# A change to a kernel

A Trainium2 kernel in raw Bass. Each change is traced through the code before it is run; then its result is given, and at the end why.

## The inputs

From the reference program:

~~~python
D_MODEL = 1024
BATCH = 1
SEQ = 512
DEPTH = 2
CHUNK = 64
LEFT_CHUNKS = 8
BAND_CHUNKS = LEFT_CHUNKS + 1
N_HEADS = 16
HEAD_DIM = D_MODEL // N_HEADS
REL_CLIP = 128
LRU_WIDTH = ((4 * D_MODEL // 3 + 127) // 128) * 128
N_LRU_BLOCKS = 16
LRU_BLOCK = LRU_WIDTH // N_LRU_BLOCKS
LRU_C = 8.0
CONV_WIDTH = 4
D_FF = 4 * D_MODEL
N_A_LAYERS = DEPTH // 2
N_B_LAYERS = DEPTH - N_A_LAYERS
EPS = 1e-6
PLE_DIM = 256
HEAD_DIM_2 = 64
DA_HEADS = 4
DA_V = 2 * HEAD_DIM_2
DA_QK = DA_HEADS * 2 * HEAD_DIM_2
DA_WIDTH = DA_HEADS * DA_V
MLA_HEADS = 8
MLA_NOPE = 64
MLA_ROPE = 32
MLA_V = 64
MLA_Q_RANK = 256
MLA_KV_RANK = 128
MLA_WIDTH = MLA_HEADS * MLA_V
SW_HEADS = 8
SW_KV_HEADS = 2
SW_GROUP = SW_HEADS // SW_KV_HEADS
SW_WINDOW = 128
SW_WIDTH = SW_HEADS * HEAD_DIM_2
N_BRANCHES = 3
REL_BUCKETS = 32
REL_MAX_DIST = 128
BIAS_HEADS = DA_HEADS + SW_HEADS
Q_BLOCK = 128
ROPE_THETA = 10000.0
NEG = -1e30
IN_TOTAL = sum(IN_SIZES)
_drawn_inputs = setup_inputs
def setup_inputs(seed=0):
    out = dict(first_inputs(seed))
    for name, value in second_inputs(seed + 1).items():
        if name != "x":
            out[name + "_2"] = value
    return out
def setup_inputs(seed=0):
    import zlib
    import numpy as np
    out = dict(_drawn_inputs(seed))
    spreads = {}
    factors = {'lru_gate_a_b': 8.0,
     'lru_gate_x_b': 8.0,
     'kv_norm_g': 5.972,
     'kv_ada_b': 7.373,
     'k_norm_g': 8.0,
     'q_norm_g': 8.0,
     'rel_bias': 3.472,
     'rel_bias_2': 2.78,
     'da_lambda_2': 4.979,
     'da_subln_2': 18.399,
     'mla_q_norm_2': 8.0,
     'mla_kv_norm_2': 3.44,
     'sw_sinks_2': 35.405,
     'norm_post_2': 3.658}
    for name, (base, spread) in spreads.items():
        noise = np.random.default_rng([zlib.crc32(name.encode()), seed]).standard_normal(out[name].shape)
        drawn = base * np.exp(spread * noise) if base else spread * noise
        out[name] = __import__('jax').numpy.asarray(drawn.astype(out[name].dtype))
    for name, factor in factors.items():
        out[name] = (out[name] * factor).astype(out[name].dtype)
    return out
~~~

## The kernel

This version passes the check below. Parts that the changes do not touch are left out, as marked.

~~~python
from contextlib import ExitStack, contextmanager
import math
import numpy as np
import concourse.bass as bass
from concourse import mybir
F32 = mybir.dt.float32
F32R = mybir.dt.float32r
I32 = mybir.dt.int32
ALU = mybir.AluOpType
ACT = mybir.ActivationFunctionType
AX = mybir.AxisListType.X
P = 128
T = 512
D = 1024
KD = D // P
NT = T // P
W = 1408
KW = W // P
# ... lines 19 to 23 left out
HD = 64
# ... lines 25 to 68 left out
    def done(self, ins, ev):
        ins.then_inc(self.sem, 1)
        if self.in_loop is None:
            self.total += 1
        else:
            self.local += 1
        self.plan["events"][ev] = (self.name, self.total + self.local, self.in_loop)
def build(nc, io, plan, counted):
    ctx = ExitStack()
    with ctx:
# ... lines 79 to 84 left out
        bh, bl = sb("bh", [P, KW, T], F32R), sb("bl", [P, KW, T], F32R)
        bC, bD, bT = sb("bC", [P, KW, T]), sb("bD", [P, KW, T]), sb("bT", [P, KW, T])
# ... lines 87 to 98 left out
        ps = [ctx.enter_context(nc.psum_tensor(f"ps{b}", [P, T], F32)) for b in range(8)]
        ident, ones, ones64, swap = (cst[:, k, :] for k in range(4))
        SG8, SNG, SSM, SIN = 8, 9, 17, 25
        SC, SLAM, SBA, SBX, SNM, SRS, SES, SRI, SLN, SSQ = 0, 8, 19, 30, 41, 45, 49, 53, 57, 60
# ... lines 103 to 105 left out
        s_bank = [sem(f"s_bank{b}") for b in range(8)]
# ... lines 107 to 132 left out
        def program(L):
# ... lines 134 to 140 left out
            def need(ev, it=None):
                who, value, in_loop = counted["events"].get(ev, ("dve", 1, None))
                if in_loop is not None:
                    value = value + (L.i if it is None else it) * counted["per_iteration"][in_loop]
                e.wait_ge(sems[who], value)
# ... lines 146 to 149 left out
            def split(u0, it, q):
                p, k = place(u0, it, q)
                if act:
                    e.wait_ge(s_raw[p], 16 * (k + 1))
                    e.wait_ge(s_unit, 2 * k + p - 1)
                    e.activation(wh[p][:], raw[p][:], ACT.Copy).then_inc(s_hi, 1)
# ... lines 156 to 204 left out
            def ada_bias(a, n, src=None):
                if isinstance(a, int):
                    dst, bias = mod[:, a:a + n], v("ada_b", a, n)
                else:
                    dst, bias = mod[:, bass.ds(a, n)], vdyn("ada_b", a, n)
# ... lines 210 to 293 left out
            def square(s, k, src, sq, wait):
# ... lines 295 to 325 left out
                    done(e.tensor_copy(part, ps[6][:, 0:NT]), s + "copy")
# ... lines 327 to 407 left out
            def split_second(u):
                p, k = place(u, 0, 0)
                if act:
                    e.wait_ge(s_unit, u - 1)
                    e.activation(wh[p][:, 4:8, :], raw[p][:, 4:8, :], ACT.Copy).then_inc(s_hi, 1)
                if dve:
                    e.wait_ge(s_hi, u + 1)
                    e.tensor_tensor(wl[p][:, 4:8, :], raw[p][:, 4:8, :], wh[p][:, 4:8, :].bitcast(F32), ALU.subtract).then_inc(s_lo, 1)
# ... lines 416 to 549 left out
            if act:
                for q in range(2):
                    e.wait_ge(s_raw[q], 16)
                    e.activation(wh[q][:], raw[q][:], ACT.Copy).then_inc(s_hi, 1)
            if dve:
# ... lines 555 to 557 left out
                for q in range(2):
                    e.wait_ge(s_hi, q + 1)
                    e.tensor_tensor(wl[q][:], raw[q][:], wh[q][:].bitcast(F32), ALU.subtract).then_inc(s_lo, 1)
# ... lines 561 to 631 left out
            def gelu_of(j, n):
# ... lines 633 to 654 left out
                if dve:
                    need(f"A{j}th")
                    e.scalar_tensor_tensor(bC[:, j, :], x2, 1.0, ps[bk][:], ALU.add, ALU.mult).then_inc(s_bank[bk], 1)
# ... lines 658 to 667 left out
            def gates_of(m):
                ba, bx = 4 + m % 2, 6 + m % 2
                t1, t2, th, q = bS[:, 1, :], bS[:, 2, :], bS[:, 3, :], bA[:, m % 4, :]
                nsp, twice = sm[:, SLAM + m:SLAM + m + 1], nsp2[:, m:m + 1]
# ... lines 672 to 702 left out
            def rounded(m):
# ... lines 704 to 706 left out
                if dve:
                    need(f"Y{m}hi")
                    done(e.tensor_tensor(bl[:, m, :], bC[:, m, :], bh[:, m, :].bitcast(F32), ALU.subtract), f"Y{m}lo")
# ... lines 710 to 779 left out
            for j in range(KW):
                if pe:
                    p, k = place(u0, 0, j)
                    e.wait_ge(s_lo, 2 * k + p + 1)
                    for blk in range(UB):
# ... lines 785 to 790 left out
                        mm = mm3(ps[bk][:], p, blk, bh[:, kt, :], bl[:, kt, :], kt == 0, kt == KW - 1)
# ... lines 792 to 841 left out
            def mlp(s, g2, ada0, nxt, between, early=None):
# ... lines 843 to 846 left out
                for c in range(N_FF):
                    for n in range(2 * KD):
# ... lines 849 to 857 left out
                        elif not up:
                            unit_pe(u0, 0, i, [(bk, used, *FULL, (bh, bl))], before=by_tile(ev) if n == KD else None)
# ... lines 860 to 882 left out
                        if up:
                            if act:
# ... lines 885 to 890 left out
                                done(e.activation(bh[:, n, :], bS[:, 2 + q, :], ACT.Copy), f"{ev}hi{n}")
# ... lines 892 to 911 left out
                        if dve and up:
                            need(f"{ev}hi{n}")
                            done(e.tensor_tensor(bl[:, n, :], bS[:, 2 + q, :], bh[:, n, :].bitcast(F32), ALU.subtract), f"{ev}lo{n}")
# ... lines 915 to 919 left out
            def norm_mod(s, n, src_cols, gain, region, fresh=None):
                sh, sc = src_cols
                mod_gain(s, n, sc, gain)
# ... lines 923 to 929 left out
            def copy_out(bank, used, dst):
                if act:
                    e.activation(dst, ps[bank][:], ACT.Copy).then_inc(s_bank[bank], 1)
            def copied(bank, used):
                e.wait_ge(s_bank[bank], used + 2)
            def turn_tile(s, bank, used, src, ready):
                if pe:
                    ready()
                    e.wait_ge(s_bank[bank], used + 1)
                    for i in range(NT):
                        mm = e.transpose(ps[bank][:, P * i:P * i + P], src(i), ident)
# ... lines 941 to 944 left out
            def pair_steps(s, steps, sc, pt):
# ... lines 946 to 951 left out
                def scores(n):
                    st = steps[n]
                    if pe:
                        st["ready"]()
                        for m in range(2):
                            if n:
                                need(f"{s}{n - 1}st{m}")
                            done(e.matmul(ps[2 + m][:, 0:st["nk"]], st["q"][m], st["k"][m], start=True, stop=True), f"{s}{n}sc{m}")
                def maximum(n):
                    st = steps[n]
                    if dve:
                        for m in range(2):
                            need(f"{s}{n}sc{m}")
                            if n >= 2:
                                need(f"{s}{n - 2}t{m}")
                            x = sc(n, m)[:, 0:st["nk"]]
                            done(e.scalar_tensor_tensor(x, ps[2 + m][:, 0:st["nk"]], st["scale"][m], st["bias"][m], ALU.mult, ALU.add), f"{s}{n}st{m}")
                            need(f"{s}{n}st{m}")
                            done(e.tensor_reduce(nm(n, m), x, AX, ALU.max, negate=True), f"{s}{n}mx{m}")
                def exponential(n, m):
                    if act:
                        need(f"{s}{n}mx{m}")
                        x = sc(n, m)[:, 0:steps[n]["nk"]]
                        done(e.activation(x, x, ACT.Exp, bias=nm(n, m), accum_out=rs(n, m)), f"{s}{n}ex{m}")
                def scaled(n, m):
                    if dve:
# ... lines 978 to 980 left out
                        x = sc(n, m)[:, 0:steps[n]["nk"]]
                        done(e.tensor_scalar(x, x, ri(n, m), None, ALU.mult), f"{s}{n}nr{m}")
                def turn(n):
                    if pe:
                        for m in range(2):
# ... lines 986 to 989 left out
                            for b in range(steps[n]["nk"] // P):
                                mm = e.transpose(ps[bank][:, at + P * b:at + P * b + P], sc(n, m)[:, P * b:P * b + P], ident)
                            done(mm, f"{s}{n}t{m}")
                def turned(n, m):
                    if act:
                        if n >= 2:
                            need(f"{s}{n - 2}pv")
                        if whole(n):
                            if m:
                                need(f"{s}{n}t1")
                                done(e.activation(pt(n, 0)[:, 0:2 * steps[n]["nk"]], ps[4 + n % 2][:, 0:2 * steps[n]["nk"]], ACT.Copy), f"{s}{n}pt1")
                        else:
                            need(f"{s}{n}t{m}")
                            done(e.activation(pt(n, m)[:, 0:steps[n]["nk"]], ps[4 + m][:, 0:steps[n]["nk"]], ACT.Copy), f"{s}{n}pt{m}")
                def values(n):
                    st = steps[n]
                    if pe:
# ... lines 1007 to 1010 left out
                        for b in range(st["nk"] // P):
                            for m in range(2):
                                x = pt(n, 0)[:, m * st["nk"]:(m + 1) * st["nk"]] if whole(n) else pt(n, m)
                                mm = e.matmul(ps[6 + n // NT % 2][HD * m:HD * m + HD, at:at + P], st["v"][m][b], x[:, P * b:P * b + P],
# ... lines 1015 to 1017 left out
            if dve:
                need(f"M0{N_FF - 1}mod1")
                done(e.tensor_scalar(sm[:, SG8:SG8 + 1], v("q_g"), HD ** -0.5, None, ALU.mult), "q_g8")
# ... lines 1021 to 1027 left out
            def key_scale(j):
                if dve:
# ... lines 1030 to 1033 left out
                    done(e.scalar_tensor_tensor(bC[:, j, :], bC[:, j, :], v("k_g"), roots(j), ALU.mult, ALU.mult), f"K{j}")
            def query_norm(k):
                if dve and k >= 3:
                    need(f"Qlo{k - 3}")
                normed_tile("Q", k, hk, q_gain, q_shift, bh, q_y)
                if k:
                    put_lo("Q", k - 1, q_y, q_shift, bh, bl)
            def head_sums(j):
# ... lines 1042 to 1046 left out
                if act:
                    need(f"K{j}sum")
                    done(e.activation(roots(j), ps[4 + j % 2][:], ACT.Sqrt, scale=1.0 / HD, bias=v("eps")), f"K{j}root")
            def query_sums(j):
                r = crow[:, 512 + 8 * j:520 + 8 * j]
                if pe:
                    e.wait_ge(s_bank[j % 4], BK[j % 4] + 1)
                    need(f"QP{j - 2}root" if j > 1 else f"K{6 + j}root")
                    for t in range(NT):
                        mm = e.matmul(ps[4 + j % 2][:, 2 * t:2 * t + 2], squares(j)[:, P * t:P * t + P], cst[:, 2, 0:P:HD],
                                      start=True, stop=True)
                    done(mm, f"QP{j}sum")
                if act:
                    need(f"QP{j}sum")
                    done(e.activation(r, ps[4 + j % 2][:, 0:2 * NT], ACT.Sqrt, scale=1.0 / HD, bias=v("eps")), f"QP{j}root")
# ... lines 1062 to 1066 left out
            for j in range(KD):
# ... lines 1068 to 1080 left out
                if act:
                    done(e.activation(bC[:, j, :], ps[bk][:], ACT.Copy), f"K{j}out")
# ... lines 1083 to 1094 left out
            put_lo("Q", KD - 1, q_y, q_shift, bh, bl)
            U[0] += KD
            u0 = U[0]
            for j in range(KD):
                bk = j % 4
                unit_pe(u0, 0, j, [(bk, BK[bk], *FULL, (bh, bl))], before=by_tile("Q") if j == 0 else None)
# ... lines 1101 to 1103 left out
                if act:
                    done(e.activation(bT[:, j, :], ps[bk][:], ACT.Copy, scale=sm[:, SG8:SG8 + 1]), f"QP{j}out")
# ... lines 1106 to 1116 left out
            raw_v, v_tok = bC[:, 8, :], lambda j: bC[:, 9 + j % 2, :].rearrange("p (i f) -> p i f", i=NT)
# ... lines 1118 to 1137 left out
            def out_high(j):
                if act:
                    need(f"A{4 * j + 3}pv")
                    done(e.activation(bh[:, j, :], ps[6 + j % 2][:], ACT.Copy), f"Ohi{j}")
            def out_low(j):
                if dve:
                    need(f"Ohi{j}")
                    done(e.tensor_tensor(bl[:, j, :], ps[6 + j % 2][:], bh[:, j, :].bitcast(F32), ALU.subtract), f"Olo{j}")
# ... lines 1146 to 1149 left out
            for n in range(N):
                j, i = n // NT, n % NT
                nk = P * (i + 1)
                steps.append(dict(
                    q=[bT[HD * m:HD * m + HD, j, P * i:P * i + P] for m in range(2)],
                    k=[bC[HD * m:HD * m + HD, j, 0:nk] for m in range(2)], nk=nk,
                    ready=(lambda j=j: first_step(j)) if i == 0 else (lambda: None),
                    scale=[r_q(j, i, m) for m in range(2)], bias=[bS[:, 2 * (j % 2) + m, T - nk:T] for m in range(2)],
                    v=[[v_tok(j)[:, b, HD * m:HD * m + HD] for b in range(i + 1)] for m in range(2)]))
# ... lines 1159 to 1169 left out
            def pair_tiles(q, tiles):
                if pe:
# ... lines 1172 to 1175 left out
                    for kt in tiles:
                        need(f"Ohi{kt}")
                        need(f"Olo{kt}")
                        mm = mm3(ps[q][:], p, kt, bh[:, kt, :], bl[:, kt, :], kt == 0, kt == KD - 1)
# ... lines 1180 to 1235 left out
            for n in range(KD):
                bk, used, end = n % 4, b[n % 4] + n // 4, n >= KD - 2
                if n in (2, 3):
                    after_pair(u0 + n, bk, used, "O", n % 2, bh, bl)
                elif n > 1:
                    unit_pe(u0, 0, n, [(bk, used, *FULL, (bh, bl))])
# ... lines 1242 to 1261 left out
            R = slice(0, P)
            cos_t, sin_t, t0, t1 = bA[R, 0, :], bA[R, 1, :], bA[R, 2, :], bA[R, 3, :]
            def rotary_table(c, n):
# ... lines 1265 to 1287 left out
                if dve and (c, n) == (1, 4):
# ... lines 1289 to 1293 left out
                    done(e.tensor_tensor(cos_t, cos_t, t0, ALU.subtract), "R7")
# ... lines 1295 to 1329 left out
            class Unit:
                def __init__(self, kind, name, dst=None, wait=None, k=0, gates=None, first=False, last=False, ready=None):
                    self.kind, self.name, self.dst, self.wait = kind, name, dst, wait
                    self.k, self.gates, self.first, self.last, self.ready = k, gates, first, last, ready
                    self.u, self.at = 0, []
            last_add = [None]
            def unit_half(it, part):
# ... lines 1337 to 1340 left out
                elif it.kind == "sum":
                    it.at.append(grab())
                if pe:
# ... lines 1344 to 1347 left out
                    if it.kind == "sum":
                        e.wait_ge(s_bank[bank], used + 1)
                        for kt in range(4):
                            o = it.dst + kt
                            if part == 0 and it.ready:
                                need(f"{it.ready}hi{kt}")
                                need(f"{it.ready}lo{kt}")
                            mm = mm3(ps[bank][:], p, 4 * part + kt, bh[:, o, :], bl[:, o, :], kt == 0, kt == 3)
                        if part == 0:
                            done(mm, it.name + "half")
                    else:
                        if part == 0:
                            e.wait_ge(s_bank[bank], used + 1)
                        for kt in range(KD // 2 * part, KD // 2 * (part + 1)):
                            if it.ready:
                                need(f"{it.ready}hi{kt}")
                                need(f"{it.ready}lo{kt}")
                            mm = mm3(ps[bank][:], p, kt, xh[:, kt, :], xl[:, kt, :], kt == 0, kt == KD - 1)
                    if part:
                        mm.then_inc(s_unit, 1)
            def out_of(it, m=0):
                bank, used = it.at[m]
                e.wait_ge(s_bank[bank], used + 2)
            def sum_out(it, m):
                bank, used = it.at[m]
                g, y = it.gates[m], bT[:, it.k + m, :]
                if dve:
                    if m == 0:
                        need(it.name + "half")
                    else:
                        unit_read(it.u, 0, 0)
                    out_of(g)
                    if last_add[0]:
                        need(last_add[0])
                    e.scalar_tensor_tensor(y if it.first else bT[:, 10, :], g.dst, 1.0, ps[bank][:], ALU.add, ALU.mult)\
# ... lines 1383 to 1387 left out
            def unit_out(it, sums_first=0, low_later=False):
                for m in range(sums_first) if it.kind == "sum" else ():
                    sum_out(it, m)
                bank, used = it.at[0]
                src = ps[bank][:]
                if act:
                    unit_read(it.u, 0, 0)
                    if it.wait:
                        it.wait()
                if it.kind == "copy" and act:
# ... lines 1398 to 1403 stand in the diff
                    if dve:
                        need(it.name + "th")
                        e.scalar_tensor_tensor(it.dst, bD[:, 10, :], 1.0, src, ALU.add, ALU.mult).then_inc(s_bank[bank], 1)
                if it.kind == "low":
                    if act:
                        done(e.activation(bC[:, 7 + it.k, :], src, ACT.Square), it.name + "sq")
                        done(e.activation(bh[:, 8 + it.k, :], src, ACT.Copy, scale=it.dst), it.name + "hi")
                    if dve:
                        need(it.name + "hi")
                        e.scalar_tensor_tensor(bl[:, 8 + it.k, :], src, it.dst, bh[:, 8 + it.k, :].bitcast(F32),
                                               ALU.mult, ALU.subtract).then_inc(s_bank[bank], 1)
                if act or not low_later:
                    split(it.u + 2, 0, 0)
                for m in range(sums_first, 2) if it.kind == "sum" else ():
                    sum_out(it, m)
                for m in range(2) if it.last else ():
                    y, at = bT[:, it.k + m, :], Y_AT[it.k + m]
                    if act:
                        need(f"{it.name}y{m}")
                        done(e.activation(bh[:, at, :], y, ACT.Copy, scale=0.5), f"{it.last}hi{it.k + m}")
                    if dve:
                        need(f"{it.last}hi{it.k + m}")
                        done(e.scalar_tensor_tensor(bl[:, at, :], y, 0.5, bh[:, at, :].bitcast(F32), ALU.mult, ALU.subtract),
# ... lines 1427 to 1439 left out
                    unit_half(it, part)
                unit_out(it, 2 if it.last else 1)
            Y_AT = [4, 5, 6, 7, 8, 9, 10, 0]
            def da_pair(s, q, k, bias, v_rows, sc, pt, o_rows):
                nm, rs, ri = (lambda n, m, c=c: sm[:, c + 2 * (n % 4) + m:c + 2 * (n % 4) + m + 1] for c in (SNG, SSM, SIN))
                nk = lambda n: P * (n % NT + 1)
                def scores(n):
                    if pe:
                        i = n % NT
# ... lines 1449 to 1457 stand in the diff
                            need(f"{s}{n}sc{m}")
                            if n >= 2:
                                need(f"{s}{n - 2}w" if m else f"{s}{n - 2}t")
                            x = sc(n, m)[:, 0:nk(n)]
                            done(e.scalar_tensor_tensor(x, ps[2 + m][:, 0:nk(n)], HD ** -0.5, bias(n // NT)[:, T - nk(n):T],
                                                        ALU.mult, ALU.add), f"{s}{n}st{m}")
                            need(f"{s}{n}st{m}")
                            done(e.tensor_reduce(nm(n, m), x, AX, ALU.max, negate=True), f"{s}{n}mx{m}")
                def exponentials(n):
                    if act:
                        for m in range(2):
                            need(f"{s}{n}mx{m}")
                            x = sc(n, m)[:, 0:nk(n)]
                            done(e.activation(x, x, ACT.Exp, bias=nm(n, m), accum_out=rs(n, m)), f"{s}{n}ex{m}")
                def combine(n):
                    if dve:
# ... lines 1474 to 1481 left out
                        x = sc(n, 0)[:, 0:nk(n)]
                        done(e.scalar_tensor_tensor(x, sc(n, 1)[:, 0:nk(n)], cf, x, ALU.mult, ALU.add), f"{s}{n}w")
                def turn(n):
                    if pe:
# ... lines 1486 to 1488 left out
                        for b in range(n % NT + 1):
                            mm = e.transpose(ps[4 + n % 2][:, P * b:P * b + P], sc(n, 0)[:, P * b:P * b + P], ident)
                        done(mm, f"{s}{n}t")
                def turned(n):
                    if act:
# ... lines 1494 to 1496 left out
                        done(e.activation(pt(n)[:, 0:nk(n)], ps[4 + n % 2][:, 0:nk(n)], ACT.Copy), f"{s}{n}pt")
# ... lines 1498 to 1517 left out
            def low_pair(s, steps, sc, pt):
# ... lines 1519 to 1525 left out
                def row(n, m):
                    nk = steps[n]["nk"]
                    return sc(n, 0)[:, nk * m:nk * m + nk] if whole(n) else sc(n, m)[:, 0:nk]
                def scores(n):
                    st = steps[n]
                    if pe:
                        st["ready"]()
# ... lines 1533 to 1536 left out
                        for m in range(2):
                            mm = e.matmul(out[m], st["q"][m], st["k"][m], start=True, stop=not st["low"])
                            if not st["low"]:
                                done(mm, f"{s}{n}sc{m}")
                        for m in range(2) if st["low"] else ():
                            done(e.matmul(out[m], st["qr"][m], st["kr"][m], start=False, stop=True), f"{s}{n}sc{m}")
                def maximum(n):
# ... lines 1544 to 1546 left out
                    for m in range(2):
                        need(f"{s}{n}sc{m}")
# ... lines 1549 to 1553 left out
                        else:
# ... lines 1555 to 1557 left out
                            done(e.scalar_tensor_tensor(row(n, m), x, HD ** -0.5, st["bias"][m], ALU.mult, ALU.add), f"{s}{n}st{m}")
# ... lines 1559 to 1561 left out
                    else:
                        need(f"{s}{n}st1")
                        x = sc(n, 0)[:, 0:2 * nk].rearrange("p (m k) -> p m k", m=2)
# ... lines 1565 to 1604 left out
                def turned(n):
                    if act:
# ... lines 1607 to 1609 left out
                        if whole(n):
                            need(f"{s}{n}t1")
                            done(e.activation(pt(n, 0)[:, 0:2 * nk], ps[4 + n % 2][:, 0:2 * nk], ACT.Copy), f"{s}{n}pt1")
                        else:
                            for m in range(2):
                                need(f"{s}{n}t{m}")
                                done(e.activation(pt(n, m)[:, 0:nk], ps[4 + m][:, 0:nk], ACT.Copy), f"{s}{n}pt{m}")
                def values(n):
                    st = steps[n]
                    if pe:
# ... lines 1620 to 1624 left out
                        for b in range(st["nk"] // P):
                            for m in range(2):
                                x = pt(n, 0)[:, m * st["nk"]:(m + 1) * st["nk"]] if whole(n) else pt(n, m)
                                mm = e.matmul(ps[6 + n // NT % 2][HD * m:HD * m + HD, at:at + P], st["v"][m][b], x[:, P * b:P * b + P],
# ... lines 1629 to 1631 left out
            def gated_turn(s, t, rows_, ready, z, at, scale):
                bank, used = grab()
                if pe:
                    ready()
# ... lines 1636 to 1642 left out
                if act:
                    e.wait_ge(s_bank[bank], used + 2)
                    done(e.activation(bh[:, at, :], z, ACT.Copy), f"{s}hi{t}")
            def gated(s, t, p, z):
# ... lines 1647 to 1649 left out
                if act:
                    need(f"{p}{t}y")
                    done(e.activation(bh[:, Z_AT[t], :], z, ACT.Copy), f"{s}hi{t % 4}")
                gated_low(s, t % 4, z, Z_AT[t])
            Z_AT = [4, 5, 6, 7, 0, 1, 2, 3]
            def gated_low(s, t, z, at):
                if dve:
                    need(f"{s}hi{t}")
                    done(e.tensor_tensor(bl[:, at, :], z, bh[:, at, :].bitcast(F32), ALU.subtract), f"{s}lo{t}")
            def gates_and_sums(name, base, tiles, ready, first=False, last=False):
                g, sums = [], []
                for m in range(KD):
                    earlier = [x for x in g if x.dst is tiles[m]]
                    by = sums[g.index(earlier[-1]) // 2] if earlier else None
                    wait = (lambda by=by, c=g.index(earlier[-1]) % 2: out_of(by, c)) if by else None
                    g.append(Unit("gate", f"{name}g{m}", tiles[m], wait))
                    if m % 2:
                        sums.append(Unit("sum", f"{name}s{m - 1}", base, None, k=m - 1, gates=g[m - 1:m + 1], first=first,
                                         last=last, ready=ready if m == 1 else None))
# ... lines 1669 to 1672 left out
            for l in range(2):
# ... lines 1674 to 1676 left out
                ah, al = (bh, bl) if l else (xh, xl)
                NB[0] += 1
                def value_tile(kt):
                    if pe:
# ... lines 1681 to 1686 left out
                        for t in range(NT):
                            r = slice(P * t, P * t + P)
# ... lines 1689 to 1724 left out
                if dve:
                    dl = crow[:, 256 * l:256 * l + 256].rearrange("p (a d) -> p a d", a=4)
                    need(f"{n}nlo{KD - 1}")
                    for m in range(2):
                        done(e.tensor_tensor(bD[:, 10, HD * m:HD * m + HD], dl[:, 2 * m, :], dl[:, 2 * m + 1, :], ALU.mult), n + "l0")
                    need(n + "l0")
                    for m in range(2):
                        done(e.tensor_reduce(sm[:, SLN + m:SLN + m + 1], bD[:, 10, HD * m:HD * m + HD], AX, ALU.add), n + "l1")
# ... lines 1733 to 1735 left out
                if dve:
                    need(n + "l2")
                    done(e.tensor_tensor(sm[:, SLN + 2:SLN + 3], sm[:, SLN + 1:SLN + 2], sm[:, SLN:SLN + 1], ALU.subtract), n + "l3")
                    need(n + "l3")
                    done(e.tensor_scalar(sm[:, SLN + 2:SLN + 3], sm[:, SLN + 2:SLN + 3], lam_init, None, ALU.subtract), n + "l4")
                    done(e.tensor_scalar(col(C_SUB), v("subln", l), 0.5 * (1.0 - lam_init), None, ALU.mult), n + "sub")
                    need(n + "l4")
                    need(n + "sub")
                if act:
                    need(f"{n}nlo{KD - 1}")
                    e.dma_start(bT[:, 4:8, :], io["da_bias"]).then_inc(s_bias, 16)
# ... lines 1747 to 1753 stand in the diff
                    s, dq, dk, lambda t: bT[:, 4 + t, :], lambda t, b: bT[:, b, P * t:P * t + P],
                    lambda k, m: bD[:, 2 * (k % 2) + m, :], lambda k: bD[:, 4 + k % 2, :], da_rows)
# ... lines 1756 to 1762 stand in the diff
                    whole_unit(it)
                low = [Unit("low", f"{n}bq{k}", v("mq_g", 2 * l + k), k=k) for k in range(2)]
                low += [Unit("low", f"{n}bkv", v("mkv_g", l), k=2)]
                rope_key = Unit("copy", f"{n}bkr", bC[:, 10, :])
                halves, state = halves_of([it for t in range(1, 4) for it in heads[t] + silu[t:t + 1]] + low + [rope_key]), [0]
                plan = [2, 2, 1, 1] * 3 + [2, 2, 2, 2] + [0, 0, 0]
                if dve:
                    e.wait_ge(s_bias, 16 * NB[0])
                sums_at = []
                def low_sums(s):
                    bank, used = grab()
                    sums_at.extend((bank, used))
                    if pe:
                        out_of(low[2])
                        e.wait_ge(s_bank[bank], used + 1)
                        for t in range(NT):
                            r = slice(P * t, P * t + P)
                            for k in range(2):
                                e.matmul(ps[bank][:, t:t + 1], bC[:, 7 + k, r], ones[:, 0:1], start=k == 0, stop=k == 1)
                            mm = e.matmul(ps[bank][:, NT + t:NT + t + 1], bC[:, 9, r], ones[:, 0:1], start=True, stop=True)
# ... lines 1783 to 1792 left out
                        need(s + "inv")
                        done(e.tensor_scalar(col(C_RQ, NT), col(C_RQ, NT), MLA_QK ** -0.5, None, ALU.mult), s + "rqs")
                for k in range(-1, N + 2):
                    if 0 <= k - 2 < N:
                        results(k - 2)
                    if 0 <= k < N:
                        combine(k)
                    if dve and k == N - 1:
                        split(rope_key.u + 2, 0, 0)
                    if k + 1 < N:
                        if pe and (k + 1) % NT == 0:
                            for it in heads[(k + 1) // NT]:
                                out_of(it)
                        scores(k + 1)
                        maximum(k + 1)
                    outs = fill(halves, plan[k + 1], state)
                    if k + 1 < N:
                        exponentials(k + 1)
                    if k == N - 1:
                        low_sums(n + "B")
                    if 0 <= k < N:
                        turn(k)
                    for it in outs:
                        unit_out(it, low_later=it is rope_key)
                    if 0 <= k < N:
                        turned(k)
# ... lines 1819 to 1830 left out
                qn, kn, qr, vt = ((lambda t, b=b, at=at: b[:, at + t, :]) for b, at in ((bC, 0), (bD, 0), (bC, 8), (bC, 4)))
                if pe:
                    out_of(rope_key)
                rotate(s + "kr", bC[:, 10, :], kr, tmp)
# ... lines 1835 to 1841 left out
                def low_rank(blks, name, bank, used):
# ... lines 1843 to 1845 left out
                    for c, (blk, src) in enumerate(blks):
                        mm = mm3(ps[bank][:], p, blk, bh[:, src, :], bl[:, src, :], c == 0, c == len(blks) - 1)
# ... lines 1848 to 1854 left out
                for t in range(4):
# ... lines 1856 to 1858 left out
                    if act:
# ... lines 1860 to 1863 left out
                        e.activation(qn(t), ps[bank][:], ACT.Copy).then_inc(s_bank[bank], 1)
# ... lines 1865 to 1873 left out
                if act:
                    need(s + "spread")
                    e.activation(bA[:, 2, :], ps[bank][:], ACT.Copy).then_inc(s_bank[bank], 1)
                if dve:
                    e.wait_ge(s_bank[bank], used + 2)
                for r in range(2):
# ... lines 1880 to 1882 left out
                    if act:
                        need(f"{s}qr{r}")
                        e.activation(raw_rope(r), ps[bank][:], ACT.Copy).then_inc(s_bank[bank], 1)
# ... lines 1886 to 1906 left out
                for t in range(NT):
                    bank, used = grab()
                    if pe:
# ... lines 1910 to 1912 left out
                        r = slice(P * t, P * t + P)
                        whk = wh[p][:, 0:4, :].rearrange("p a b -> p (a b)")
                        wlk = wl[p][:, 0:4, :].rearrange("p a b -> p (a b)")
                        e.matmul(ps[bank][:], bh[:, 10, r], wlk, start=True, stop=False)
                        e.matmul(ps[bank][:], bl[:, 10, r], whk, start=False, stop=False)
                        mm = e.matmul(ps[bank][:], bh[:, 10, r], whk, start=False, stop=True)
# ... lines 1919 to 1922 left out
                    if act:
# ... lines 1924 to 1929 left out
                        e.activation(vt(t), ps[bank][:], ACT.Copy, scale=col(C_RK + t)).then_inc(s_bank[bank], 1)
# ... lines 1931 to 1940 left out
                z_of = lambda t: (bA[:, 2, :], bC[:, 10, :])[t % 2]
                sw_q = lambda t: bC[:, 2 + t % 2, :]
                sw_bias = lambda t: bC[:, 8 + t % 2, :]
                sw_k, sw_raw, sw_v = bC[:, 0, :], bC[:, 1, :], by_block(bD[:, 2, :])
# ... lines 1945 to 1955 left out
                for k in range(N):
                    t, i = k // NT, k % NT
                    if k < NM:
                        r = [slice(HD * m, HD * m + HD) for m in range(2)]
                        rr = [slice(HD * m + 32 * (t % 2), HD * m + 32 * (t % 2) + 32) for m in range(2)]
                        nk = P * (i + 1)
                        steps.append(dict(
                            low=True, sink=None, nk=nk, scale=col(C_RQ + i), ready=low_ready if k == 0 else nothing, values=nothing,
                            q=[qn(t)[r[m], P * i:P * i + P] for m in range(2)], k=[kn(t)[r[m], 0:nk] for m in range(2)],
                            qr=[qr(t // 2)[rr[m], P * i:P * i + P] for m in range(2)], kr=[kr[rr[m], 0:nk] for m in range(2)],
                            v=[[vt(b)[:, HD * (2 * t + m):HD * (2 * t + m) + HD] for b in range(i + 1)] for m in range(2)]))
                    else:
# ... lines 1968 to 1970 left out
                        r = [slice(HD * m, HD * m + HD) for m in range(2)]
                        sink = [crow[:, C_NEG + 8 * l + t:C_NEG + 8 * l + t + 5:4],
                                vec[:, VEC["sinks"] + 8 * l + t:VEC["sinks"] + 8 * l + t + 5:4]]
                        steps.append(dict(
                            low=False, sink=sink, nk=nk,
                            ready=(lambda t=t: [out_of(units[x]) for x in ((f"q{t}", "k") if t == 0 else (f"q{t}",))]) if i == 0 else nothing,
# ... lines 1977 to 1984 left out
                th = [bC[:, 4 + m, :] for m in range(4)] + [bT[:, 8, :], bT[:, 9, :]]
                gC, sC = gates_and_sums(n + "H", 0, th + th[:2], n + "Mc", last=n + "Y")
                gC[4].wait, gC[5].wait = (lambda: out_of(sB[3], 0)), (lambda: out_of(sB[3], 1))
                bz = [Unit("silu", f"{n}bz{t}", z_of(t)) for t in range(4)]
                cz = [Unit("silu", f"{n}cz{t}", z_of(t)) for t in range(4)]
                units["k"] = Unit("copy", f"{n}ck", sw_k, lambda: need(f"{s}3sc1"))
                units["v"] = Unit("copy", f"{n}cv", sw_raw, lambda: need(f"{s}7sc1"))
                for t in range(4):
                    units[f"q{t}"] = Unit("copy", f"{n}cq{t}", sw_q(t), lambda t=t: need(f"{s}{(11, 15, 19, 23)[t]}sc1"))
# ... lines 1994 to 2049 left out
                for m in range(KD):
                    bk, used, end = m % 4, b[m % 4] + m // 4, m >= KD - 2
                    for part, x in ((0, 0), (0, 1), (1, 0), (1, 1)) if pe and m == 0 else ((0, bk), (1, bk)) if pe and m > 1 else ():
# ... lines 2053 to 2056 left out
                        for kt in range(4 * part, 4 * part + 4):
# ... lines 2058 to 2061 left out
                            mm = mm3(ps[x][:], p, kt, bh[:, at, :], bl[:, at, :], kt == 0, kt == KD - 1)
# ... lines 2063 to 2068 left out
                    if act:
                        e.activation(bC[:, m, :], ps[bk][:], ACT.Copy).then_inc(s_bank[bk], 1)
                    square(s + "z", m, bC[:, m, :], zsq(m), lambda: e.wait_ge(s_bank[bk], used + 2))
# ... lines 2072 to 2074 left out
                    if m == 1:
                        if dve:
                            e.wait_ge(s_aux, 32 + 16 * l)
                        for k in range(2):
                            if act:
                                e.wait_ge(s_aux, 32 + 16 * l)
                                done(e.activation(bh[:, 1 + k, :], bD[:, k, :], ACT.Copy), f"{n}phi{k}")
                            if dve:
                                need(f"{n}phi{k}")
                                done(e.tensor_tensor(bl[:, 1 + k, :], bD[:, k, :], bh[:, 1 + k, :].bitcast(F32), ALU.subtract),
# ... lines 2085 to 2090 left out
                def side(i):
# ... lines 2092 to 2098 left out
                    for kt in range(2):
                        mm = mm3(ps[m][:], p, 2 * m + kt, bh[:, 1 + kt, :], bl[:, 1 + kt, :], kt == 0, kt == 1)
# ... lines 2101 to 2107 left out
                def side_out(i):
                    q, m = i // 4, i % 4
                    if act:
# ... lines 2111 to 2114 left out
                        e.activation(bT[:, i, :], ps[m][:], ACT.Copy).then_inc(s_bank[m], 1)
                for i in range(2):
                    side_out(i)
                for i in range(KD):
# ... lines 2119 to 2124 left out
                    if dve:
                        done(e.scalar_tensor_tensor(bC[:, i, :], bC[:, i, :], v("post_g", 8 * l + i), ps[7][:],
                                                    ALU.mult, ALU.mult), f"{s}n{i}")
                        need(f"{s}n{i}")
                        done(e.tensor_tensor(h[:, i, :], h[:, i, :], bC[:, i, :], ALU.add), f"{n}xy{i}")
                    if act:
                        need(f"{n}xy{i}")
                        done(e.activation(xh[:, i, :], h[:, i, :], ACT.Copy), f"{n}xhi{i}")
                    if pool and i < KD - 1:
                        need(f"{n}xhi{i}")
                        done(e.tensor_tensor(xl[:, i, :], h[:, i, :], xh[:, i, :].bitcast(F32), ALU.subtract), f"{n}xlo{i}")
# ... lines 2136 to 2148 left out
                for m in range(KD):
# ... lines 2150 to 2188 left out
                    if l == 0:
                        early = (lambda k: v("pre_g", 8 + k), bh, bl)
# ... lines 2191 to 2220 left out
def _stream(a):
# ... lines 2222 to 2231 left out
    def cols(n, width=P):
        return slice(n, n + width)
# ... lines 2234 to 2266 left out
    heads = [np.r_[HD * t:HD * (t + 1), HD * (t + 4):HD * (t + 5)] for t in range(4)]
    for l in range(2):
# ... lines 2269 to 2273 left out
        def head_cols(at, width, hs):
            return np.concatenate([np.arange(at + width * g, at + width * g + HD) for g in hs])
        wa, wb, wc = a["w_br_a_2"][l], a["w_br_b_2"][l], a["w_br_c_2"][l][np.concatenate(heads)]
# ... lines 2277 to 2280 left out
        for t in range(4):
            for name in ("aq", "ak", "az"):
# ... lines 2283 to 2288 left out
        for r in range(2):
            for k in range(2):
                block(w_q, P * k, np.concatenate([np.arange(MLA_QK * g + HD, MLA_QK * (g + 1)) for g in (4 * r, 4 * r + 2, 4 * r + 1, 4 * r + 3)]))
        for t in range(4):
            block(w_kv, 0, head_cols(0, P, (2 * t, 2 * t + 1)))
        for t in range(4):
            block(w_kv, 0, head_cols(HD, P, (2 * t, 2 * t + 1)))
# ... lines 2296 to 2300 left out
        sw_q = lambda t: column(w, o["cq"] + heads[t])
        sw_z = lambda t: column(w, o["cz"] + heads[t])
# ... lines 2303 to 2386 left out
def kernel(**inputs):
# ... lines 2388 to 2400 left out
    cst[:HD, 2, :HD] = 1.0
    cst[HD:, 2, HD:] = 1.0
# ... lines 2403 to 2413 left out
    for _ in range(2):
        nc = bacc.Bacc("TRN2", target_bir_lowering=False, num_devices=1)
        io = {k: nc.dram_tensor(f"in_{k}", x.shape, mybir.dt.from_np(x.dtype), kind="ExternalInput").ap()
              for k, x in ins.items()}
        io["out"] = nc.dram_tensor("out", (P, KD, T), F32, kind="ExternalOutput").ap()
# ... lines 2419 to 2425 left out
~~~

## The check

Each version is built for the chip and then run in the instruction-level simulator with its race detector on. The run must end, and the outputs must be finite and agree with the reference within bounds. A version can fail by a data race, a semaphore race, a deadlock, NaN or inf, wrong values, a read of memory that it has not written, or a refusal by the build. The simulator fills memory that was never written with NaN and refuses most reads of bytes that still belong to an earlier tile.

## Change 1, to the kernel above

~~~diff
--- before.py
+++ after.py
@@ -1398,6 +1398,32 @@
                     e.activation(it.dst, src, ACT.Copy).then_inc(s_bank[bank], 1)
                 if it.kind == "gate" and act:
                     e.activation(it.dst, src, ACT.Tanh, scale=0.5).then_inc(s_bank[bank], 1)
+                lower, upper = slice(0, HD), slice(HD, P)
+                if it.kind == "query":
+                    q0, q1 = it.dst
+                    if act:
+                        e.activation(q0[lower, :], src[lower, :], ACT.Copy)
+                        done(e.activation(q1[upper, :], src[upper, :], ACT.Copy), it.name + "hi")
+                    if dve:
+                        need(it.name + "hi")
+                        e.tensor_tensor(q0[upper, :], src[lower, :], q0[lower, :].bitcast(F32), ALU.subtract)
+                        e.tensor_tensor(q1[lower, :], src[upper, :], q1[upper, :].bitcast(F32), ALU.subtract)\
+                         .then_inc(s_bank[bank], 1)
+                if it.kind == "key":
+                    (kh0, kh1), (kl0, kl1) = it.dst
+                    if act:
+                        e.activation(kh0[lower, :], src[lower, :], ACT.Copy)
+                        done(e.activation(kh1[upper, :], src[upper, :], ACT.Copy), it.name + "hi")
+                        e.activation(kh0[upper, :], src[lower, :], ACT.Copy)
+                        done(e.activation(kh1[lower, :], src[upper, :], ACT.Copy), it.name + "twice")
+                    if dve:
+                        need(it.name + "hi")
+                        e.tensor_tensor(kl0[lower, :], src[lower, :], kh0[lower, :].bitcast(F32), ALU.subtract)
+                        e.tensor_tensor(kl1[upper, :], src[upper, :], kh1[upper, :].bitcast(F32), ALU.subtract)
+                        e.tensor_tensor(kl0[upper, :], src[lower, :], kh0[lower, :].bitcast(F32), ALU.subtract)
+                        need(it.name + "twice")
+                        e.tensor_tensor(kl1[lower, :], src[upper, :], kh1[upper, :].bitcast(F32), ALU.subtract)\
+                         .then_inc(s_bank[bank], 1)
                 if it.kind == "silu":
                     if act:
                         done(e.activation(bD[:, 10, :], src, ACT.Tanh, scale=0.5), it.name + "th")
@@ -1449,9 +1475,9 @@
                         for m in range(2):
                             if n:
                                 need(f"{s}{n - 1}st{m}")
-                            r = slice(HD * m, HD * m + HD)
-                            done(e.matmul(ps[2 + m][:, 0:nk(n)], q(n // NT)[r, P * i:P * i + P], k(n // NT)[r, 0:nk(n)],
-                                          start=True, stop=True), f"{s}{n}sc{m}")
+                            x, (kh, kl) = q(n // NT)[m][:, P * i:P * i + P], k(n // NT)
+                            e.matmul(ps[2 + m][:, 0:nk(n)], x, kh[m][:, 0:nk(n)], start=True, stop=False)
+                            done(e.matmul(ps[2 + m][:, 0:nk(n)], x, kl[m][:, 0:nk(n)], start=False, stop=True), f"{s}{n}sc{m}")
                 def maximum(n):
                     if dve:
                         for m in range(2):
@@ -1747,7 +1773,10 @@
                 for t in range(NT):
                     if act:
                         done(e.activation(bT[:, t, :], ps[2 + t][:], ACT.Copy, scale=sm[:, t:t + 1]), f"{n}v{t}")
-                dq, dk = (lambda t: bC[:, t % 2, :]), (lambda t: bC[:, 2 + t % 2, :])
+                def dq(t):
+                    return [bh[:, 4 * (t % 2) + m, :] for m in range(2)]
+                def dk(t):
+                    return [[x[:, 4 * (t % 2) + 2 + m, :] for m in range(2)] for x in (bh, bl)]
                 da_rows = lambda t: bD[:, 6 + t, :].rearrange("p (i f) -> p i f", i=NT)
                 s = n + "D"
                 scores, maximum, exponentials, combine, turn, turned, values, results = da_pair(
@@ -1756,7 +1785,7 @@
                 N = 4 * NT
                 def scored(t):
                     return (lambda: need(f"{s}{4 * t - 5}sc1")) if t > 1 else None
-                heads = [[Unit("copy", f"{n}aq{t}", dq(t), scored(t), ready=n + "n" if t == 0 else None), Unit("copy", f"{n}ak{t}", dk(t), scored(t))] for t in range(4)]
+                heads = [[Unit("query", f"{n}aq{t}", dq(t), scored(t), ready=n + "n" if t == 0 else None), Unit("key", f"{n}ak{t}", dk(t), scored(t))] for t in range(4)]
                 silu = [Unit("silu", f"{n}az{t}", bS[:, t, :]) for t in range(4)]
                 banks(NARROW)
                 for it in heads[0] + silu[:1]:
~~~

### Trace

1. The diff, hunk by hunk.
- Hunk 1 adds unit kinds "query" and "key" in `unit_out`. ScalarE and VectorE read `ps[bank]` and write partition halves of `bh`/`bl` slices. New events are `hi` and `twice`, and VectorE now increments `s_bank[bank]`.
- Hunk 2 replaces the K=64 fp32 score matmul with two K=128 float32r matmuls into `ps[2 + m]`, with the event `sc{m}` on the second.
- Hunk 3 moves `dq(t)` to `bh` columns 4(t%2)+m and `dk(t)` to `bh` and `bl` columns 4(t%2)+2+m.
- Hunk 4 changes the kinds of the `aq` and `ak` units.

2. Arithmetic. After a "query" unit, `q0` holds hi(map 0) on partitions 0-63 and lo(map 0) on 64-127. `q1` holds lo(map 1) on 0-63 and hi(map 1) on 64-127. `kh0` and `kl0` hold map 0's key hi and lo on both halves, and `kh1`, `kl1` the same for map 1. The matmul `x, kh[m]` contracts 128 rows and gives (qhi+qlo)·khi; the second adds (qhi+qlo)·klo. The sum is the full product. Every half of the six slices is written: 2+2 writes for the query, 4+4 for the key. No unwritten half reaches the PE.

3. Operands. `bh` and `bl` are F32R, so both matmul operands share a dtype. Each VectorE subtract has one PSUM input and one SBUF input, which start on the same partition (`src[lower]` with `q0[lower]`, `src[upper]` with `kh1[upper]`). The outputs shifted by 64 partitions (`q0[upper]` from `src[lower]`, `kh0[upper]` on ScalarE) start at quadrant boundaries 0 or 64. The Trainium skill, "VectorE: DVE Perf Modes", restricts start partitions between two SBUF inputs, and these instructions have only one. Whether the builder refuses shifted outputs is not settled by printed lines.

4. Accumulation. For each m, `start=True` is followed directly by `start=False` on the same bank 2+m and columns 0:nk, with nk = 128, 256, 384, 512. The wait `need(f"{s}{n - 1}st{m}")` still stands before the first matmul. Matmuls finish in program order, so `sc{m}` on the second covers both.

5. Bank counts. "copy" incremented `s_bank[bank]` once from ScalarE. The new kinds increment it once from VectorE. `out_of` waits for `used + 2` and the count is unchanged. In "query", VectorE reads the bank only after `hi`, the last ScalarE read, so the two engines do not overlap there.

6. Two engines on one bank in "key". ScalarE issues four reads of `src`: lower, upper (`hi`), lower again, upper again (`twice`). VectorE waits `need(it.name + "hi")` and then reads `src[lower]`, `src[upper]`, `src[lower]` before it reaches `need(it.name + "twice")`. ScalarE's third instruction `e.activation(kh0[upper, :], src[lower, :], ACT.Copy)` reads partitions 0-63 of the bank, and nothing holds it against VectorE's first subtract on the same partitions. The Trainium skill, "PSUM — Partial Sum Buffer", states that two engines on the same bank and quadrant collide, read against read included. The suspicion stays open: on the chip this is a collision hazard, from the first key unit `ak0`. The `twice` wait only protects the bank's release.

7. Who else owns `bh`/`bl` columns 0-7 during this phase? The line `ah, al = (bh, bl) if l else (xh, xl)` gives layer l=1 its operand in `bh`, `bl`, and `early = (lambda k: v("pre_g", 8 + k), bh, bl)` at `l == 0` writes it there, eight tiles for KD = 8. The use of `ah` inside `value_tile` is left out. The unit matmuls read `xh[:, kt, :], xl[:, kt, :]` and wait on `{it.ready}hi{kt}`, `lo{kt}` with ready `n + "n"`. The first write to `bh[:, 0, :]` by unit `aq0` follows `unit_read`, so it follows PE work issued after `value_tile` and after `nlo7`. ScalarE also passes `need(f"{n}nlo{KD - 1}")` and the `v{t}` copies first. That order covers PE and the norm readers as far as printed. For l=0 the earlier readers of `bh`/`bl` on PE are matmuls, ordered the same way.

8. Slot reuse over t. t=0 uses `bh` 0,1 (q), `bh` 2,3 and `bl` 2,3 (k). t=1 uses 4,5 and 6,7. t=2 returns to 0-3, t=3 to 4-7. `scored(2)` needs `D3sc1` and `scored(3)` needs `D7sc1`, the last score steps of heads 0 and 1. ScalarE takes this wait through `it.wait()`. VectorE inherits it through `need(hi)`, since `hi` completes after ScalarE's wait. The write-after-read on PE is closed by those lines.

9. The read-after-write towards PE. Before `scores(k + 1)` at k+1 = 0, 4, 8, 12, PE runs `out_of(it)` for both units of the head, which waits on the increment of VectorE's last subtract. For "key", that instruction follows `need(twice)`, so all four ScalarE writes are done. The three earlier VectorE writes carry no increment and are covered by being earlier on the in-order queue than the incrementing one. The same holds for `q0[lower]` and `kh0[lower]`, written by ScalarE one instruction before `hi`.

10. Same-engine neighbours. VectorE's subtracts read only ScalarE-written halves (`kh0[lower]`, `kh1[upper]`, `q0[lower]`, `q1[upper]`) and write disjoint halves. ScalarE's third and fourth writes go to `kh0[upper]` and `kh1[lower]`, which VectorE does not read. The low units use `bh`/`bl` columns 8-10, outside 0-7.

11. Later writers of columns 0-7. `gated_turn` and `gated_low` write `bh[:, at, :]` and `bl[:, at, :]`, and branch A's sums take a base column. These writes previously had no score matmul to wait for in those columns. They follow `results`, which depends on exponentials and so on `sc1` of the step concerned. Head 3 reads columns 4-7 until step 15, and head 2 reads 0-3 until step 11. Where branch A's gated outputs are placed and issued is left out, after the loop; no printed line puts one inside the loop.

12. Deadlock. VectorE now waits on `hi` and `twice` inside `unit_out`, after `maximum(k + 1)` and before `combine(k + 1)`. ScalarE reaches those copies after `exponentials(k + 1)`, `unit_read` and `it.wait()`, which need only earlier PE work and VectorE's `mx`. `split(it.u + 2, 0, 0)` follows on both engines as before. No cycle forms.

13. Weighing. Values, counts, slot reuse and waits towards PE close on printed lines. The one open fault is step 6: ScalarE's reads three and four of the key bank are unordered against VectorE's first three reads of the same quadrants, on every key unit. The check counts a PSUM bank conflict as a data race. The pair is read against read, so a detector that only tracks writes could let it through, which leaves a real chance of a pass. The forecast is a data race at the first "key" unit.

Verdict before the run: it fails with a data race (chance of passing: 40 in 100).

### Result

The version failed with a data race.

~~~text
PsumBankConflict: PSUM bank conflict (core 0): DVE READ(ps1) and the earlier Activation READ(ps1) both use PSUM bank 1, partitions 0-31, and nothing orders them: the earlier instruction is Activation instruction #961 and engine DVE is only synchronized with Activation instructions through #960.
Prior Instruction I-15693 : ACT Activation out=[dt.float32r@bh_set+361472:[[5632, 64], [1, 512]]] in=[dt.float32@ps1_set:[[512, 64], [1, 512]], 0, 1, 0] func=ActivationFunctionType.Copy 
Current Instruction I-20065 : DVE TensorTensor wait:S[lane_act]>=532 out=[dt.float32r@bl_set+1024:[[5632, 64], [1, 512]]] in=[dt.float32@ps1_set:[[512, 64], [1, 512]], dt.float32@bh_set+1024:[[5632, 64], [1, 512]]] op=AluOpType.subtract 
~~~

## Trying a fix

Step 6 found it: Activation #961 is `kh0[upper, :]` from `src[lower, :]` on ps1; DVE's first subtract, to `kl0[lower, :]`, waits only for `hi`, #960. DVE must wait for `twice` before all four subtracts. The query branch has no ScalarE read after its `hi`.

~~~diff
--- before.py
+++ after.py
@@ -1418,9 +1418,8 @@
                         done(e.activation(kh1[lower, :], src[upper, :], ACT.Copy), it.name + "twice")
                     if dve:
-                        need(it.name + "hi")
+                        need(it.name + "twice")
                         e.tensor_tensor(kl0[lower, :], src[lower, :], kh0[lower, :].bitcast(F32), ALU.subtract)
                         e.tensor_tensor(kl1[upper, :], src[upper, :], kh1[upper, :].bitcast(F32), ALU.subtract)
                         e.tensor_tensor(kl0[upper, :], src[lower, :], kh0[lower, :].bitcast(F32), ALU.subtract)
-                        need(it.name + "twice")
                         e.tensor_tensor(kl1[lower, :], src[upper, :], kh1[upper, :].bitcast(F32), ALU.subtract)\
                          .then_inc(s_bank[bank], 1)
~~~

`twice` is on the last of ScalarE's four in-order reads of the bank, so every VectorE read follows them all. The bank is still released once, and ScalarE needs nothing from these subtracts before `twice`, so no cycle or count change arises. The remaining risk is a later owner of `bh` or `bl` columns 0-7 in left-out lines, which the first conflict could have hidden. A pass is the likelier result. Chance of passing: 82 in 100.

The patched version passed the check.

The run confirms that `twice` orders the key unit's bank reads; it was not run on a chip. The patch cures the fault and keeps the whole change. It gives up VectorE's overlap with ScalarE's last two reads. "DVE must wait for `twice` before all four subtracts" is too strong: the first reads only partitions 0-63, so it needs ScalarE's third read, not the fourth, which reads 64-127.

## Why change 1 failed

The rule comes from the Trainium skill, "PSUM — Partial Sum Buffer": two engines on one bank and quadrant collide, reads against reads included. By that page, if the reads overlap in time, a chip would end the run with status 1004 and the colliding reads would mostly return wrong data (not run). Before the change `ak` was a "copy" unit: ScalarE alone read its bank, once, and that read released it.

The trace in hindsight. Step 6 decided it. One clause there is false: "The `twice` wait only protects the bank's release". It also orders VectorE's fourth subtract, a read of `src[upper]`, after ScalarE's fourth read, and puts ScalarE's writes before PE's `out_of`.

The first result settles step 13's doubt: the detector reports read against read. The build also accepted outputs shifted by 64 partitions, the doubt of step 3. Steps 7 and 11 rested on left-out lines about who owns `bh`/`bl`; the patched version keeps columns 0-7 and passed, which clears them in the simulator. No second fault showed.

To carry over. When two engines access one PSUM bank, check that every pair of their accesses that shares a quadrant is ordered, one way or the other, reads against reads included. A wait for the write that an instruction consumes does not cover the other engine's later accesses to that bank.
